# A change to a kernel

A Trainium2 kernel in Tile. Each change is traced through the code before it is run; then its result is given, and at the end why.

## The inputs

From the reference program:

~~~python
D_MODEL = 1024
BATCH = 1
SEQ = 1024
DEPTH = 1
DEC_BATCH = 8
DEC_SEQ = 8
PAST_LEN = 8192
PAGE_SIZE = 128
D_INNER = D_MODEL
HEAD_DIM = 64
N_HEADS = D_INNER // HEAD_DIM
N_GROUPS = 2
HEADS_PER_GROUP = N_HEADS // N_GROUPS
D_STATE = 128
CONV_WIDTH = 4
CONV_DIM = D_INNER + 2 * N_GROUPS * D_STATE
SSD_CHUNK = 128
D_POOL = D_MODEL // 2
POOL_WINDOWS = (2, 4, 8, 16)
N_POOL_GROUPS = len(POOL_WINDOWS)
POOL_GROUP = D_POOL // N_POOL_GROUPS
POOL_HIST = max(POOL_WINDOWS) - 1
N_BRANCHES = 2
EPS = 1e-6
IN_SPLITS = (D_INNER, CONV_DIM, N_HEADS, D_POOL, D_POOL, N_BRANCHES * D_MODEL)
D_IN_PROJ = sum(IN_SPLITS)
IN_OFFSETS = tuple(int(v) for v in np.cumsum(IN_SPLITS)[:-1])
kernel_name = 'hybrid_ssd_pool_gated_decoder_step'
F32 = jnp.float32
_first_inputs = setup_inputs
_narrow_inputs = setup_inputs
~~~

The reference program's inputs, by name, type and shape:

~~~text
x_prompt: float32 [1, 1024, 1024]
x_sample: float32 [8, 8, 1024]
state_conv: float32 [1, 8, 3, 1536]
state_ssm: float32 [1, 8, 16, 64, 128]
state_pool: float32 [1, 8, 15, 512]
norm_pre: float32 [1, 1024]
w_in: float32 [1, 1024, 5648]
conv_w: float32 [1, 4, 1536]
conv_b: float32 [1, 1536]
dt_bias: float32 [1, 16]
a_log: float32 [1, 16]
d_skip: float32 [1, 16]
ssm_norm: float32 [1, 1024]
w_branch_a: float32 [1, 1024, 1024]
pool_mix: float32 [1, 4, 128, 128]
pool_scale: float32 [1, 512]
w_branch_b: float32 [1, 512, 1024]
w_out: float32 [1, 1024, 1024]
norm_post: float32 [1, 1024]
~~~

## The kernel

This version passes the check below. Parts that the changes do not touch are left out, as marked.

~~~python
from collections import defaultdict
from contextlib import ExitStack
import concourse.bass as bass
import concourse.tile as tile
from concourse import mybir
from concourse._compat import with_exitstack
from concourse.masks import make_identity
F32 = mybir.dt.float32
F32R = mybir.dt.float32r
I32 = mybir.dt.int32
AF = mybir.ActivationFunctionType
ALU = mybir.AluOpType
D_MODEL = 1024
KD = 8
LP = 1024
DB, DS = 8, 8
NS = DB * DS
LT = LP + NS
CHUNKS = ((0, 256), (256, 640), (640, LT))
CTILES = ((0, 1), (2, 3, 4), (5, 6, 7, 8))
EPS = 1e-6
C_Z, C_X, C_B, C_C, C_DT, C_U, C_G, C_GA, C_GB = 0, 1024, 2048, 2304, 2560, 2576, 3088, 3600, 4624
WINDOWS = (2, 4, 8, 16)
HIST = 15
ZP = 13
ZQ = 8
class Slots:
    def __init__(self, pool, tag, n):
        self.pool, self.tag, self.free = pool, tag, n
@with_exitstack
def hybrid_decoder_step(
    ctx: ExitStack,
    tc: tile.TileContext,
    x_prompt, x_sample, state_conv, state_ssm, state_pool, norm_pre, w_in, conv_w, conv_b,
    dt_bias, a_log, d_skip, ssm_norm, w_branch_a, pool_mix, pool_scale, w_branch_b, w_out, norm_post,
    yp, ys, conv_p, ssm_p, pool_p, conv_s, ssm_s, pool_s,
):
    nc = tc.nc
    ctx.enter_context(tc.manual_schedule())
    cst = ctx.enter_context(tc.tile_pool(name="cst", bufs=1))
    sm = ctx.enter_context(tc.tile_pool(name="sm", bufs=6))
    zp = ctx.enter_context(tc.tile_pool(name="zp", bufs=ZP))
    rp = ctx.enter_context(tc.tile_pool(name="rp", bufs=6))
    wp = ctx.enter_context(tc.tile_pool(name="wp", bufs=2))
    dp = ctx.enter_context(tc.tile_pool(name="dp", bufs=1, space=bass.MemoryType.DRAM))
    px = ctx.enter_context(tc.tile_pool(name="px", bufs=2, space=bass.MemoryType.PSUM))
    uid = [0]
    def nm(s):
        uid[0] += 1
        return f"{s}_{uid[0]}"
    big = [Slots(zp, "z", ZP)]
    owner = {}
    def zt(shape=(128, LT), dt=F32):
        for s in big:
            if s.free:
                s.free -= 1
                t = s.pool.tile(list(shape), dt, tag=s.tag, name=nm(s.tag))
                owner[id(t)] = (s, t)
                return t
        raise AssertionError("no slot is free")
    def zfree(*ts):
        for t in ts:
            owner.pop(id(t))[0].free += 1
    def rt(n=384):
        return rp.tile([128, 512], F32, tag="r", name=nm("r"))[:, 0:n]
    def mt(shape, dt=F32):
        return sm.tile(shape, dt, tag="m", name=nm("m"))
    def ct(shape, name, dt=F32):
        return cst.tile(shape, dt, name=name)
    def bank(tag):
        return px.tile([128, 512], F32, tag=tag, name=nm(tag))
    def tiny(shape):
        return sm.tile(shape, F32, tag="t", name=nm("t"))
    def split(hi, lo, src, eng=None):
        nc.scalar.copy(hi, src)
        (eng or nc.vector).tensor_tensor(lo, src, hi.bitcast(F32), op=ALU.subtract)
    def bc(ap, n):
        return ap.unsqueeze(len(ap.shape)).to_broadcast(list(ap.shape) + [n])
    main, pe, post = [], defaultdict(list), defaultdict(list)
    def at(slot, fn, *args, key=1):
        post[slot].append((key, len(post[slot]), fn, args))
    def at_pe(slot, fn, *args):
        pe[slot].append((fn, args))
    mtags = ["m0"]
    def psum_main():
        t = mtags.pop(0)
        mtags.append(t)
        return bank(t)
    class Slab:
        def __init__(self, src, col, kn):
            self.src, self.col, self.kn = src, col, kn
        def dma(self):
            self.raw = wp.tile([128, 8, 128], F32, tag="raw", bufs=1, name=nm("raw"))
            nc.sync.dma_start(self.raw[:, 0:self.kn],
                              self.src.rearrange("(k p) e -> p k e", p=128)[:, 0:self.kn, self.col:self.col + 128])
        def conv(self, eng=None):
            self.hi = wp.tile([128, 8, 128], F32R, tag="whi", name=nm("whi"))
            self.lo = wp.tile([128, 8, 128], F32R, tag="wlo", name=nm("wlo"))
            n = self.kn
            split(self.hi[:, 0:n], self.lo[:, 0:n], self.raw[:, 0:n], eng)
        def w(self, k, p):
            return (self.lo if p == 2 else self.hi)[:, k]
    slabs = []
    def group3(slab, c, rhs):
        a, b = CHUNKS[c]
        box = {}
        def emit():
            ps = box["ps"] = psum_main()
            for k in range(slab.kn):
                for p in range(3):
                    nc.tensor.matmul(ps[:, 0:b - a], slab.w(k, p), rhs(k, p)[:, a:b], start=k == 0 and p == 0,
                                     stop=k == slab.kn - 1 and p == 2)
        main.append(emit)
        t = len(main) - 1
        if all(s is not slab for _, s in slabs):
            slabs.append((t, slab))
        return t, box
    ident = ct([128, 128], "ident")
    make_identity(nc, ident)
    rows = [x_prompt[0, 128 * t:128 * t + 128, :] for t in range(8)] + [x_sample.rearrange("b t d -> (b t) d")]
    outs = [yp[0, 128 * t:128 * t + 128, :] for t in range(8)] + [ys.rearrange("b t d -> (b t) d")]
    hp_ctx = tc.tile_pool(name="hp", bufs=1)
    hpool = hp_ctx.__enter__()
    Hhi = hpool.tile([128, KD, LT], F32R, name="Hhi")
    Hlo = hpool.tile([128, KD, LT], F32R, name="Hlo")
    def hrhs(k, p):
        return (Hlo if p == 1 else Hhi)[:, k]
    sb_ctx = tc.tile_pool(name="sb", bufs=1, side="right")
    sb = sb_ctx.__enter__()
    hst = sb.tile([128, 4, 256], F32, name="hst")
    es = sb.tile([128, 8, NS], F32, name="es")
    s0_ctx = tc.tile_pool(name="s0", bufs=1, side="right")
    s1 = s0_ctx.__enter__()
    cur = {}
    def stl(shape, tag, bufs):
        return cur["s"].tile(shape, F32, tag=tag, bufs=bufs, name=nm(tag))
    half = ct([128, 9], "half")
    nc.gpsimd.memset(half, -0.5)
    def rsqrt(dst, ssq, n, scale):
        nc.gpsimd.tensor_scalar(dst, ssq, scale, EPS, op0=ALU.mult, op1=ALU.add)
        nc.gpsimd.tensor_tensor(dst, dst, half[0:n, 0:dst.shape[1]], op=ALU.pow)
    npre = zt((128, D_MODEL))
    xts = []
    def load_x(t):
        n = 128 if t < 8 else NS
        xt = zt((128, D_MODEL))
        nc.sync.dma_start(xt[0:n], rows[t])
        xts.append(xt)
    def head_norm(t):
        n = 128 if t < 8 else NS
        xt = xts[t]
        sq = tiny([128, 1])
        rs = tiny([128, 1])
        xn = s1.tile([128, D_MODEL], F32, tag="xn", bufs=4, name=nm("xn"))
        nc.scalar.activation(xn[0:n], xt[0:n], AF.Square, accum_out=sq[0:n])
        rsqrt(rs[0:n], sq[0:n], n, 1.0 / D_MODEL)
        if t not in (3, 5, 7):
            nc.vector.scalar_tensor_tensor(xn[0:n], xt[0:n], rs[0:n], npre[0:n], op0=ALU.mult, op1=ALU.mult)
        else:
            nc.gpsimd.tensor_scalar(xn[0:n], xt[0:n], rs[0:n], None, op0=ALU.mult)
            nc.gpsimd.tensor_tensor(xn[0:n], xn[0:n], npre[0:n], op=ALU.mult)
        zfree(xt)
        return xn
    def head_T(t, xn):
        n = 128 if t < 8 else NS
        for hf in range(2):
            ps = bank("xb")
            for k in range(4):
                kk = 4 * hf + k
                nc.tensor.transpose(ps[:, k * 128:k * 128 + n], xn[0:n, kk * 128:kk * 128 + 128], ident[0:n, 0:n])
            src = ps.rearrange("p (k n) -> p k n", k=4)[:, :, 0:n]
            sl = slice(128 * t, 128 * t + n)
            split(Hhi[:, 4 * hf:4 * hf + 4, sl], Hlo[:, 4 * hf:4 * hf + 4, sl], src)
    tri = ct([128, 128], "tri")
    ones = ct([128, 128], "ones")
    btri = ct([128, 128], "btri")
    bones = ct([128, 128], "bones")
    bm = ct([64, 8], "bm")
    i2 = ct([32, 16], "i2")
    par = ct([128, 72], "par")
    dsk = ct([128, 8], "dsk")
    ba = mt([128, 2, 16])
    bias_b, na = ba[:, 0], ba[:, 1]
    histc = [sm.tile([128, 6, 24], F32, tag="hist", bufs=2, name=nm("histc")) for _ in range(2)]
    coll = ct([128, 12, 27], "coll")
    cw = lambda k, i: par[:, 12 * k + i:12 * k + i + 1]
    cb = lambda i: par[:, 48 + i:49 + i]
    sn = lambda j: par[:, 60 + j:61 + j]
    psc = lambda k: par[:, 68 + k:69 + k]
    def consts():
        nc.gpsimd.memset(ones, 1.0)
        nc.gpsimd.affine_select(tri, ones, [[1, 128]], ALU.is_ge, 0.0, base=0, channel_multiplier=-1)
        nc.gpsimd.memset(bones, 0.0)
        b64 = bones[0:64, 0:64].rearrange("p (b t) -> p b t", t=8)
        o64 = ones[0:64, 0:64].rearrange("p (b t) -> p b t", t=8)
        nc.gpsimd.affine_select(b64, o64, [[-8, 8], [0, 8]], ALU.is_ge, 0.0, base=0, channel_multiplier=1)
        nc.gpsimd.affine_select(b64, b64, [[8, 8], [0, 8]], ALU.is_ge, 0.0, base=7, channel_multiplier=-1)
        nc.gpsimd.memset(btri, 0.0)
        nc.gpsimd.tensor_tensor(btri[0:64, 0:64], bones[0:64, 0:64], tri[0:64, 0:64], op=ALU.mult)
        nc.gpsimd.tensor_copy(bm, b64[:, :, 0])
        nc.gpsimd.tensor_tensor(i2, ident[0:32, 0:16], ident[0:32, 16:32], op=ALU.add)
    pbox = {}
    def params_dma():
        prow = pbox["p"] = mt([72, 128])
        nc.sync.dma_start(prow[0:48], conv_w[0].rearrange("k (t p) -> (k t) p", p=128))
        nc.sync.dma_start(prow[48:60], conv_b[0].rearrange("(t p) -> t p", p=128))
        nc.sync.dma_start(prow[60:68], ssm_norm[0].rearrange("(t p) -> t p", p=128))
        nc.sync.dma_start(prow[68:72], pool_scale[0].rearrange("(t p) -> t p", p=128))
    def hist_dma():
        for hf in range(2):
            hr = pbox["h", hf] = s1.tile([24, 768], F32, tag="xn", bufs=4, name=nm("xn"))
            nc.sync.dma_start(hr, state_conv[0].rearrange("b k c -> (b k) c")[:, 768 * hf:768 * hf + 768])
        for q in range(2):
            nc.sync.dma_start(dsk[64 * q:64 * q + 64],
                              d_skip[0].rearrange("(j q) -> q j", q=2)[q].partition_broadcast(64),
                              allow_slow_non_contiguous=True)
        nc.sync.dma_start(bias_b, dt_bias[0].partition_broadcast(128))
        nc.sync.dma_start(na, a_log[0].partition_broadcast(128))
    def params_T():
        ps = bank("pst")
        nc.tensor.transpose(ps[:, 0:72], pbox["p"], ident[0:72, 0:72])
        nc.vector.tensor_scalar(par[:, 0:60], ps[:, 0:60], 0.5, None, op0=ALU.mult)
        nc.vector.tensor_copy(par[:, 60:72], ps[:, 60:72])
    def hist_T():
        for hf in range(2):
            ps = bank("pst")
            for i in range(6):
                nc.tensor.transpose(ps[:, 24 * i:24 * i + 24], pbox["h", hf][:, 128 * i:128 * i + 128], ident[0:24, 0:24])
            nc.vector.tensor_copy(histc[hf], ps[:, 0:144].rearrange("p (i k) -> p i k", i=6))
        nc.scalar.activation(na, na, AF.Exp)
        nc.vector.tensor_scalar(na, na, -1.0, None, op0=ALU.mult)
    X, Bt, Ct = [None] * 8, [None] * 2, [None] * 2
    class Conv:
        def __init__(self, i):
            self.i, self.slab = i, Slab(w_in[0], C_X + 128 * i, 8)
            self.R, self.A = {}, {}
        def alloc(self):
            o = self.o = zt()
            i = self.i
            if i < 8:
                X[i] = o
            elif i < 10:
                Bt[i - 8] = o
            else:
                Ct[i - 10] = o
        def group(self, c):
            t, box = group3(self.slab, c, hrhs)
            at(t + 1, self.evac, c, box, key=0)
            at(t + 2, self.taps, c, key=2)
            at(t + 3, self.fin, c, key=1)
            return t
        def evac(self, c, box):
# ... lines 253 to 259 left out
            R = self.R[c] = rt(3 + w)
# ... lines 261 to 272 left out
            A = self.A[c] = rt(w)
            nc.scalar.activation(A, R[:, 0:w], AF.Identity, bias=cb(i), scale=cw(0, i))
        def taps(self, c):
            i, R, A = self.i, self.R[c], self.A[c]
            w = A.shape[1]
            for k in range(1, 4):
                nc.vector.scalar_tensor_tensor(A, R[:, k:k + w], cw(k, i), A, op0=ALU.mult, op1=ALU.add)
        def fin(self, c):
            a, b = CHUNKS[c]
            n = min(b, LP) - a
            A = self.A[c]
            T = rt(A.shape[1])
            nc.scalar.activation(T, A, AF.Tanh)
            nc.vector.scalar_tensor_tensor(self.o[:, a:a + n], T[:, 0:n], 1.0, A[:, 0:n], op0=ALU.add, op1=ALU.mult)
            if c == 2:
                v = lambda t: bass.AP(t.tensor, t[:, n + 3:n + 4].offset, [list(t.ap[0]), [11, 8], [1, 8]])
                nc.vector.scalar_tensor_tensor(self.o[:, LP:LT].rearrange("p (b t) -> p b t", b=8), v(T), 1.0, v(A),
                                               op0=ALU.add, op1=ALU.mult)
# ... lines 291 to 294 left out
    dscr = dp.tile([2, 16, LT], F32, name="dscr")
    class DtStep:
        def load(self):
            self.raw = mt([128, 8, 16])
            nc.sync.dma_start(self.raw, w_in[0].rearrange("(k p) e -> p k e", p=128)[:, :, C_DT:C_DT + 16])
        def conv(self):
            self.st = s1.tile([128, 8, 128], F32R, tag="dst", name="dst")
            nc.gpsimd.memset(self.st.bitcast(F32), 0.0)
            split(self.st[:, :, 0:16], self.st[:, :, 16:32], self.raw)
        def group(self, c):
            a, b = CHUNKS[c]
            box = {}
            def emit():
                ps = box["ps"] = psum_main()
                for k in range(8):
                    for p in range(2):
                        nc.tensor.matmul(ps[:, 0:b - a], self.st[:, k], (Hlo if p else Hhi)[:, k, a:b],
                                         start=k == 0 and p == 0, stop=k == 7 and p == 1)
            main.append(emit)
            t = len(main) - 1
            at(t + 1, self.evac, c, box)
            if c == 2:
                at_pe(t + 2, self.tok)
                at(t + 2, self.softplus)
                at_pe(t + 4, self.cums)
                at(t + 4, self.cums_post)
                at_pe(t + 5, self.rowsT)
                at(t + 5, self.rows_post)
                at(t + 6, self.store)
            return t
        def evac(self, c, box):
            a, b = CHUNKS[c]
            if c == 0:
                self.dtr = zt((32, LT))
            nc.scalar.copy(self.dtr[:, a:b], box["ps"][0:32, 0:b - a])
        def tok(self):
            pd = self.pd = bank("pst")
            nc.vector.memset(pd[:, 0:144], 0.0)
            for t in range(9):
                n = 128 if t < 8 else NS
                nc.tensor.matmul(pd[0:n, 16 * t:16 * t + 16], self.dtr[:, 128 * t:128 * t + n], i2, start=True, stop=True)
            zfree(self.dtr)
        def softplus(self):
            self.tmp = zt((128, 5, 9, 16))
            v, tt, u, e, r = (self.tmp[:, i] for i in range(5))
            self.adt = v
# ... lines 341 to 343 left out
            nc.scalar.activation(tt, tt, AF.Exp, scale=-1.0)
            nc.vector.tensor_scalar(u, tt, 1.0, None, op0=ALU.add)
            nc.vector.tensor_scalar(e, u, 1.0, None, op0=ALU.subtract)
            nc.vector.tensor_tensor(e, tt, e, op=ALU.subtract)
            nc.vector.reciprocal(r, u)
# ... lines 349 to 353 left out
        def cums(self):
            ps = self.pc = bank("pst")
            nc.tensor.matmul(ps[:, 0:128], tri, self.adt[:, 0:8], start=True, stop=True)
            nc.tensor.matmul(ps[:, 128:144], btri, self.adt[:, 8], start=True, stop=True)
            nc.tensor.matmul(ps[:, 144:272], ones, self.adt[:, 0:8], start=True, stop=True)
            nc.tensor.matmul(ps[:, 272:288], bones, self.adt[:, 8], start=True, stop=True)
        def cums_post(self):
            ps = self.pc
            flat = lambda a: a.rearrange("p t h -> p (t h)")
            nc.vector.tensor_copy(flat(acm), ps[:, 0:144])
            nc.scalar.activation(flat(cdec), ps[:, 144:288], AF.Exp)
            nc.vector.tensor_tensor(flat(dte), ps[:, 144:288], flat(acm), op=ALU.subtract)
            nc.scalar.activation(dte, dte, AF.Exp)
        def rowsT(self):
            self.pr = [bank("pst"), bank("pst"), bank("pyo")]
            for c in range(8):
                nc.tensor.matmul(self.pr[c // 4][0:16, 128 * (c % 4):128 * (c % 4) + 128], self.adt[:, c], tri, start=True, stop=True)
            nc.tensor.matmul(self.pr[2][0:16, 0:NS], self.adt[0:64, 8], btri[0:64, 0:64], start=True, stop=True)
            zfree(self.tmp)
        def rows_post(self):
            self.act, self.eat = zt((16, LT)), zt((16, LT))
            for i, p in enumerate(self.pr):
                n = 512 if i < 2 else NS
                sl = slice(512 * i, 512 * i + n)
                nc.vector.tensor_copy(self.act[:, sl], p[0:16, 0:n])
                nc.scalar.activation(self.eat[:, sl], p[0:16, 0:n], AF.Exp)
        def store(self):
            nc.sync.dma_start(dscr[0], self.act)
            nc.sync.dma_start(dscr[1], self.eat)
            zfree(self.act, self.eat)
    BCs = {}
    class Unit:
        def __init__(self, c, u):
            self.c, self.u, self.g = c, u, u // 2
            self.cols = slice(128 * c, 128 * c + 128)
            self.hd = slice(4 * u, 4 * u + 4)
        def place(self, t):
# ... lines 391 to 394 left out
            if self.u % 2 == 0 and self.c == 0:
                at_pe(t - 4, self.bcT, 0)
                at(t - 4, self.bc_post, 0, key=3)
            at_pe(t - 2, self.xT)
# ... lines 399 to 408 left out
        def bcT(self, c, p=None):
            p = self.pb = bank("xb") if p is None else p
            cols = slice(128 * c, 128 * c + 128)
            B, C = Bt[self.g][:, cols], Ct[self.g][:, cols]
            nc.tensor.transpose(p[:, 256:384], B, ident)
            nc.tensor.matmul(p[:, 384:512], B, C, start=True, stop=True)
        def bc_post(self, c):
            p = self.pb
            BC = BCs[c, self.g] = mt([128, 2, 128])
            nc.scalar.copy(BC[:, 0], p[:, 256:384])
            nc.vector.tensor_tensor(BC[:, 1], p[:, 384:512], tri, op=ALU.mult)
        def load_a(self):
            if self.g and self.c % 5 > 2:
                q = 512 * (self.u % 2)
                self.A = smp["z"][self.c % 5 - 3][:, q:q + 512].rearrange("p (h l) -> p h l", h=4)
            else:
                self.A = stl([128, 4, 128], "sa", 6)
            nc.sync.dma_start(self.A, dscr[0, self.hd, self.cols].partition_broadcast(128))
        def load_e(self):
            if self.c:
                self.E = stl([128, 2, 128], "se", 4)
                for q in range(2):
                    src = dscr[1, self.hd, self.cols].rearrange("(i q) l -> q i l", q=2)[q]
                    nc.sync.dma_start(self.E[64 * q:64 * q + 64], src.partition_broadcast(64))
        def xT(self):
            p = self.px = bank("xb")
            for i in range(2):
                nc.tensor.transpose(p[:, 128 * i:128 * i + 128], X[2 * self.u + i][:, self.cols], ident)
            if self.u % 2 == 0 and self.c < 7:
                self.bcT(self.c + 1, p)
        def prep(self):
            if self.g and self.c % 3 == 2:
                self.XX = rt(512).rearrange("p (a h q) -> p a h q", a=2, h=4)
            else:
                self.XX = stl([128, 2, 4, 64], "sx", 4)
            XX = self.XX
            p = self.px
            nc.vector.tensor_tensor(XX[:, 0], p[:, 0:256].rearrange("p (h q) -> p h q", h=4), bc(dtv[:, self.c, self.hd], 64), op=ALU.mult)
            nc.gpsimd.tensor_tensor(XX[:, 1], XX[:, 0], bc(dte[:, self.c, self.hd], 64), op=ALU.mult)
        def decay(self):
            A = self.A
            for h in range(4):
                hh = 4 * self.u + h
                nc.scalar.activation(A[:, h], A[:, h], AF.Relu, bias=acm[:, self.c, hh:hh + 1], scale=-1.0)
            nc.scalar.activation(A, A, AF.Exp, scale=-1.0)
        def mask(self):
            A = self.A
            nc.gpsimd.tensor_tensor(A, A, BCs[self.c, self.g][:, 1].unsqueeze(1).to_broadcast([128, 4, 128]), op=ALU.mult)
        def mats(self):
            py = self.py = bank("pyo")
            XX, A = self.XX, self.A
            hs = hst[:, self.u]
            for i in range(2):
                for q in range(2):
                    nc.tensor.matmul(py[64 * q:64 * q + 64, 128 * i:128 * i + 128], XX[:, 0, 2 * i + q], A[:, 2 * i + q], start=True, stop=True)
            if self.c:
                for i in range(2):
                    nc.tensor.matmul(py[:, 256 + 128 * i:384 + 128 * i], hs[:, 128 * i:128 * i + 128], Ct[self.g][:, self.cols], start=True, stop=True)
            self.ps = bank("pst")
            nc.tensor.matmul(self.ps[:, 0:256], BCs[self.c, self.g][:, 0], XX[:, 1].rearrange("p h q -> p (h q)"), start=True, stop=True)
        def fade(self):
            if self.c:
                hv = hst[:, self.u].rearrange("p (h q) -> p h q", h=4)
                nc.gpsimd.tensor_tensor(hv, hv, bc(cdec[:, self.c, self.hd], 64), op=ALU.mult)
        def state(self):
            hs = hst[:, self.u]
            if self.c == 0:
                nc.vector.tensor_copy(hs, self.ps[:, 0:256])
            else:
                nc.vector.tensor_tensor(hs, hs, self.ps[:, 0:256], op=ALU.add)
        def out(self):
            py = self.py
            if self.c:
                E = self.E
                nc.vector.tensor_tensor(E, py[:, 256:512].rearrange("p (i l) -> p i l", i=2), E, op=ALU.mult)
                nc.vector.tensor_tensor(E, py[:, 0:256].rearrange("p (i l) -> p i l", i=2), E, op=ALU.add)
            for i in range(2):
                j = 2 * self.u + i
                xv = X[j][:, self.cols]
                nc.vector.scalar_tensor_tensor(xv, xv, dsk[:, j:j + 1], self.E[:, i] if self.c else py[:, 128 * i:128 * i + 128],
                                               op0=ALU.mult, op1=ALU.add)
        def endT(self):
            p = self.pe = bank("pst")
            for i in range(2):
                nc.tensor.transpose(p[:, 128 * i:128 * i + 128], hst[:, self.u, 128 * i:128 * i + 128], ident)
        def end(self):
            so = mt([128, 2, 128])
            nc.vector.tensor_copy(so, self.pe[:, 0:256].rearrange("p (i n) -> p i n", i=2))
            u = self.u
            dst = ssm_p[0, 0].rearrange("h p n -> (h p) n")[256 * u:256 * u + 256].rearrange("(i r) n -> r i n", i=2)
            nc.sync.dma_start(dst, so)
    SC = slice(LP, LT)
    smp = {}
    zs = ct([128, 8, NS], "zs")
    def common_a():
        for q in range(2):
            src = dscr[1, :, SC].rearrange("(i q) l -> q i l", q=2)[q]
            nc.sync.dma_start(es[64 * q:64 * q + 64], src.partition_broadcast(64))
        M = smp["M"] = zt((64, 16, NS))
        nc.sync.dma_start(M, dscr[0, :, SC].partition_broadcast(64))
    def common_b():
        M = smp["M"]
        nc.vector.tensor_tensor(M, M, bc(acm[0:64, 8], NS), op=ALU.subtract)
        nc.vector.tensor_scalar(M, M, 0.0, None, op0=ALU.min)
    def common_c():
        nc.scalar.activation(smp["M"], smp["M"], AF.Exp)
    def common_pe(g):
        p = smp["p"] = bank("pst")
        nc.tensor.transpose(p[0:64, 0:128], Bt[g][:, SC], ident)
        nc.tensor.matmul(p[0:64, 128:192], Bt[g][:, SC], Ct[g][:, SC], start=True, stop=True)
    def common_post(g):
        p, M = smp["p"], smp["M"]
        bst = smp["B", g] = ct([64, 128], f"bst{g}")
        nc.scalar.copy(bst, p[0:64, 0:128])
        cm = mt([64, 64])
        nc.vector.tensor_tensor(cm, p[0:64, 128:192], btri[0:64, 0:64], op=ALU.mult)
        mg_ = M[:, 8 * g:8 * g + 8]
        nc.gpsimd.tensor_tensor(mg_, mg_, cm.unsqueeze(1).to_broadcast([64, 8, NS]), op=ALU.mult)
    def pad_c(g):
        cs = smp["C", g] = hst[:, g].rearrange("p (b t) -> p b t", b=8)
        nc.gpsimd.memset(cs, 0.0)
        nc.gpsimd.tensor_copy(cs[:, :, 0:8], Ct[g][:, SC].rearrange("p (b t) -> p b t", b=8))
    class Pair:
        def __init__(self, j):
            self.j, self.g = j, j // 4
# ... lines 534 to 547 left out
        def load(self):
            j = self.j
            zv = lambda i: smp["z"][i][:, 0:1024].rearrange("p (b n) -> p b n", b=8)
            self.h0 = zv(j % 6 - 4) if j % 6 > 3 else stl([128, 8, 128], "h0", 4)
            self.hT = zv(2) if j % 3 == 2 else None
            nc.sync.dma_start(self.h0, state_ssm[0, :, 2 * j:2 * j + 2].rearrange("b h p n -> (h p) b n"))
        def bk(self):
            K, B = stl([96, 2, 4, 128], "bk", 1), mt([64, 2, 128], F32R)
            K = smp["K"] = K.bitcast(F32R)
            split(B[:, 0], B[:, 1], smp["B", self.g])
            for hf in range(2):
                r = slice(32 * hf, 32 * hf + 32)
                m = bc(bm[r, 4 * hf:4 * hf + 4], 128)
                for i, (eng, w) in enumerate(((nc.gpsimd, 0), (nc.vector, 1), (nc.gpsimd, 0))):
                    eng.tensor_tensor(K[32 * i:32 * i + 32, hf], B[r, w].bitcast(F32).unsqueeze(1).to_broadcast([32, 4, 128]), m, op=ALU.mult)
        def T(self):
            self.pt = [bank("xb"), bank("xb")]
            for b in range(8):
                nc.tensor.transpose(self.pt[b // 4][:, 128 * (b % 4):128 * (b % 4) + 128], self.h0[:, b], ident)
        def xT(self):
            p = self.px = bank("pst")
            for i in range(4):
                nc.tensor.transpose(p[0:64, 128 * i:128 * i + 128], X[self.j + i][:, SC], ident)
        def xprep(self):
            x0 = smp["x0", self.g] = rt(512)[0:64]
            x1 = rt(512)[0:64]
            S = smp["xs"] = smp["z"][3][0:96, 0:1024].rearrange("p (a x) -> p a x", a=2)
# ... lines 575 to 583 left out
        def prep(self):
            j = self.j
            if self.hT is None:
                self.hT = stl([128, 8, 128], "hT", 2)
            hT = self.hT
            for hf in range(2):
                nc.scalar.copy(hT[:, 4 * hf:4 * hf + 4], self.pt[hf].rearrange("p (b n) -> p b n", b=4))
            dec = es[:, j].rearrange("p (b t) -> p b t", t=8)[:, :, 7]
            nc.gpsimd.tensor_tensor(self.h0, self.h0, bc(dec, 128), op=ALU.mult)
        def mats(self):
            j, cs = self.j, smp["C", self.g]
            py = self.py = bank("pyo")
            for b in range(8):
                c = b % 4
                nc.tensor.matmul(py[32 * c:32 * c + 32, 128 * (b // 4):128 * (b // 4) + 128], cs[:, b], self.hT[:, b],
                                 start=True, stop=True, tile_position=(0, 32 * c))
            self.pn = [bank("pst"), bank("pst")]
            for hf in range(2):
                nc.tensor.matmul(self.pn[hf], smp["xs"][:, hf, 128 * (j % 4):128 * (j % 4) + 128],
                                 smp["K"][:, hf].rearrange("p b n -> p (b n)"), start=True, stop=True)
        def evac(self):
            self.y2 = mt([128, 256])
            nc.scalar.copy(self.y2, self.py[:, 0:256])
        def state(self):
            for hf in range(2):
                hv = self.h0[:, 4 * hf:4 * hf + 4].rearrange("p b n -> p (b n)")
                nc.vector.tensor_tensor(hv, hv, self.pn[hf], op=ALU.add)
        def fold(self):
            j, py = self.j, self.py
            for q in range(2):
                nc.tensor.matmul(py[64 * q:64 * q + 64, 256:320], smp["x0", self.g][:, 64 * (2 * (j % 4) + q):64 * (2 * (j % 4) + q) + 64],
                                 smp["M"][:, 2 * j + q], start=True, stop=True)
            pick = ident.rearrange("p (b t) -> p b t", t=32)[:, :, 0:8]
            for hf in range(2):
                nc.tensor.matmul(py[:, 320 + 32 * hf:352 + 32 * hf], self.y2[:, 128 * hf:128 * hf + 128], pick, start=True, stop=True)
        def out(self):
            j, py = self.j, self.py
            tm = mt([128, NS])
            xv = X[j][:, SC]
            nc.vector.tensor_tensor(tm, py[:, 320:384], es[:, j], op=ALU.mult)
            nc.vector.tensor_tensor(tm, py[:, 256:320], tm, op=ALU.add)
            nc.vector.scalar_tensor_tensor(xv, xv, dsk[:, j:j + 1], tm, op0=ALU.mult, op1=ALU.add)
        def store(self):
            j = self.j
            nc.sync.dma_start(ssm_s[0, :, 2 * j:2 * j + 2].rearrange("b h p n -> (h p) b n"), self.h0)
    class ZTile:
        def __init__(self, j):
            self.j, self.slab = j, Slab(w_in[0], C_Z + 128 * j, 8)
        def group(self, c):
            t, box = group3(self.slab, c, hrhs)
            at(t + 1, self.gate, c, box, key=2)
            return t
        def gate(self, c, box):
            a, b = CHUNKS[c]
            n = min(b, LP) - a
            ps = box["ps"]
            T = rt(b - a)
            nc.scalar.activation(T, ps[:, 0:b - a], AF.Tanh, scale=0.5)
            nc.vector.scalar_tensor_tensor(T[:, 0:n], T[:, 0:n], 1.0, ps[:, 0:n], op0=ALU.add, op1=ALU.mult)
            xv = X[self.j][:, a:a + n]
            nc.vector.scalar_tensor_tensor(xv, xv, 0.5, T[:, 0:n], op0=ALU.mult, op1=ALU.mult)
            if c == 2:
                nc.vector.scalar_tensor_tensor(zs[:, self.j], T[:, n:n + NS], 1.0, ps[:, n:n + NS], op0=ALU.add, op1=ALU.mult)
    yhl = {}
    class Norm:
        def __init__(self, g):
            self.g = g
        def place(self, sq, rs, sc):
            for c in range(3):
                at(sq[c], self.squares, c, key=3)
                at_pe(sq[c] + 1, self.sums, c)
                at(sq[c] + 1, self.collect, c, key=0)
            at(rs, self.rstd, key=1)
            for c in range(3):
                at_pe(sc[c][0], self.spread, c)
                at(sc[c][0], self.scale, c, key=3)
        def squares(self, c):
            a, b = CHUNKS[c]
            s = self.s = rt(b - a)
            nc.scalar.activation(s, X[4 * self.g][:, a:b], AF.Square)
            for i in range(1, 4):
                q = rt(b - a)
                nc.scalar.activation(q, X[4 * self.g + i][:, a:b], AF.Square)
                nc.vector.tensor_tensor(s, s, q, op=ALU.add)
        def sums(self, c):
            a, b = CHUNKS[c]
            self.p = bank("pst")
            for i, t in enumerate(CTILES[c]):
                n = 128 if t < 8 else NS
                nc.tensor.matmul(self.p[0:n, t:t + 1], self.s[:, 128 * i:128 * i + n], ones[:, 0:1], start=True, stop=True)
        def collect(self, c):
            if c == 0:
                self.rs = tiny([128, 9])
                nc.vector.memset(self.rs[64:128, 8:9], 1.0)
            t = CTILES[c]
            m = t[-1] if c == 2 else t[-1] + 1
            nc.vector.tensor_copy(self.rs[:, t[0]:m], self.p[:, t[0]:m])
            if c == 2:
                nc.vector.tensor_copy(self.rs[0:64, 8:9], self.p[0:64, 8:9])
        def rstd(self):
            rs = self.rs
            rsqrt(rs, rs, 128, 1.0 / 512)
        def spread(self, c):
            p = self.pb = bank("xb")
            for i, t in enumerate(CTILES[c]):
                n = 128 if t < 8 else NS
                nc.tensor.matmul(p[:, 128 * i:128 * i + n], self.rs[0:n, t:t + 1].to_broadcast([n, 128]), ident[0:n, 0:n], start=True, stop=True)
        def scale(self, c):
            a, b = CHUNKS[c]
            g4 = range(4 * self.g, 4 * self.g + 4)
            v = {}
            for j in list(g4) + [None]:
                if j is not None:
                    if c == 0:
                        yhl[j] = (zt(dt=F32R), zt(dt=F32R))
                    v[j] = rt(b - a)
                    nc.vector.scalar_tensor_tensor(v[j], X[j][:, a:b], sn(j), self.pb[:, 0:b - a], op0=ALU.mult, op1=ALU.mult)
                    if c == 2:
                        zfree(X[j])
                p = 4 * self.g + 3 if j is None else j - 1
                if p in v:
                    split(yhl[p][0][:, a:b], yhl[p][1][:, a:b], v[p])
    mg = [None] * 8
    def yrhs(k0):
        return lambda k, p: yhl[k0 + k][1 if p == 1 else 0]
    def branch_a0(m):
        slab = Slab(w_branch_a[0, 0:512], 128 * m, 4)
        def fin(c, box):
            a, b = CHUNKS[c]
            if c == 0:
                mg[m] = zt()
            nc.vector.tensor_copy(mg[m][:, a:b], box["ps"][:, 0:b - a])
        for c in range(3):
            t, box = group3(slab, c, yrhs(0))
            at(t + 1, fin, c, box, key=2)
    sgs = {}
    def gate_a(m):
        slab = Slab(w_in[0], C_GA + 128 * m, 8)
        def fin(c, box):
            a, b = CHUNKS[c]
            if m == 0 and c == 0:
                sgs["z"] = zt()
            s = sgs[m, c] = rt(b - a) if m else sgs["z"][:, a:b]
            nc.scalar.activation(s, box["ps"][:, 0:b - a], AF.Sigmoid)
        for c in range(3):
            t, box = group3(slab, c, hrhs)
            at(t + 1, fin, c, box, key=2)
        return t
    def branch_a1(m):
        slab = Slab(w_branch_a[0, 512:1024], 128 * m, 4)
        def fin(c, box):
            a, b = CHUNKS[c]
            v = mg[m][:, a:b]
            nc.vector.tensor_tensor(v, box["ps"][:, 0:b - a], v, op=ALU.add)
            nc.vector.tensor_tensor(v, v, sgs[m, c], op=ALU.mult)
            if m == 0 and c == 2:
                zfree(sgs["z"])
        for c in range(3):
            t, box = group3(slab, c, yrhs(4))
            at(t + 1, fin, c, box, key=2)
        return t
    inv = ct([128, 4, 16], "inv")
    pool = {}
    def pool_setup():
        pr = pool["r"] = zt((120, 512))
        nc.sync.dma_start(pr, state_pool[0].rearrange("b k c -> (b k) c"))
        pi = mt([128, 16], I32)
        pf = mt([128, 16])
        nc.gpsimd.iota(pi, [[1, 16]], base=1, channel_multiplier=0)
        nc.gpsimd.tensor_copy(pf, pi)
        for k, w in enumerate(WINDOWS):
            nc.vector.tensor_scalar(inv[:, k], pf, float(w), None, op0=ALU.min)
        nc.vector.reciprocal(inv, inv)
    def pool_T():
        p = bank("pst")
        for k in range(4):
            nc.tensor.transpose(p[:, 120 * k:120 * k + 120], pool["r"][:, 128 * k:128 * k + 128], ident[0:120, 0:120])
        for k in range(0, 4, 2):
            h = sm.tile([128, 2, 120], F32, tag="hist", bufs=2, name=nm("histp"))
            nc.vector.tensor_copy(h, p[:, 120 * k:120 * k + 240].rearrange("p (k n) -> p k n", k=2))
            pool["h", k], pool["h", k + 1] = h[:, 0], h[:, 1]
        zfree(pool["r"])
    yb = {}
    class Pool:
        def __init__(self, k):
            self.k, self.w = k, WINDOWS[k]
            self.us, self.gs = Slab(w_in[0], C_U + 128 * k, 8), Slab(w_in[0], C_G + 128 * k, 8)
            self.sg = None
        def u_groups(self):
            for c in range(3):
                t, box = group3(self.us, c, hrhs)
                if c == 0:
                    at(t, self.load, key=5)
                    at(t + 2, self.mixw)
                at(t + 1, self.windows, c, box, key=2)
                if c == 2:
                    at_pe(t + 4, self.stT)
                    at(t + 4, self.st, key=2)
            return t
        def load(self):
            self.raw = mt([128, 128])
            nc.sync.dma_start(self.raw, pool_mix[0, self.k])
        def mixw(self):
            self.pm = mt([128, 2, 128], F32R)
            split(self.pm[:, 0], self.pm[:, 1], self.raw)
        def windows(self, c, box):
            k, w, ps = self.k, self.w, box["ps"]
            a, b = CHUNKS[c]
            n = min(b, LP) - a
            if c == 0:
                self.hi, self.lo = zt(dt=F32R), zt(dt=F32R)
            hi, lo = self.hi, self.lo
            U = rt(HIST + n)
# ... lines 797 to 810 left out
            while s < w:
                e = 2 * s - 1
                T = rt(HIST + n)
                nc.vector.tensor_tensor(T[:, e:], S[:, e:], S[:, e - s:HIST + n - s], op=ALU.add)
                S = T
# ... lines 816 to 824 left out
            if c == 2:
                S, s = Us, 1
                while s < w:
                    e = 2 * s - 1
                    T = mt([128, 8, 23])
                    nc.vector.tensor_tensor(T[:, :, e:], S[:, :, e:], S[:, :, e - s:23 - s], op=ALU.add)
                    S = T
# ... lines 832 to 836 left out
        def stT(self):
            p = self.p = bank("pst")
            nc.tensor.transpose(p[0:HIST, 0:128], self.U[:, 384:384 + HIST], ident)
            nc.tensor.transpose(p[0:120, 128:256], self.cs.rearrange("p b t -> p (b t)"), ident)
        def st(self):
            o, k, p = mt([120, 2, 128]), self.k, self.p
            nc.scalar.copy(o[0:HIST, 0], p[0:HIST, 0:128])
            nc.scalar.copy(o[:, 1], p[0:120, 128:256])
            nc.sync.dma_start(pool_p[0, 0, :, 128 * k:128 * k + 128], o[0:HIST, 0])
            nc.sync.dma_start(pool_s[0].rearrange("b t c -> (b t) c")[:, 128 * k:128 * k + 128], o[:, 1])
        def g_groups(self):
            for c in range(3):
                t, box = group3(self.gs, c, hrhs)
                at(t + 1, self.silu, c, box, key=1)
            return t
        def silu(self, c, box):
            a, b = CHUNKS[c]
            if c == 0:
                self.sg = zt()
            nc.scalar.activation(self.sg[:, a:b], box["ps"][:, 0:b - a], AF.Silu)
        def mix_groups(self):
            box = {}
            def emit():
                for c, (a, b) in enumerate(CHUNKS):
                    ps = box[c] = psum_main()
                    for p in range(3):
                        nc.tensor.matmul(ps[:, 0:b - a], self.pm[:, 1 if p == 2 else 0], (self.lo if p == 1 else self.hi)[:, a:b],
                                         start=p == 0, stop=p == 2)
            main.append(emit)
            t = len(main) - 1
            at(t + 1, self.out, box, key=1)
            return t
        def out(self, box):
            k = self.k
            zfree(self.hi, self.lo)
            yb[k] = (zt(dt=F32R), zt(dt=F32R))
            for c, (a, b) in enumerate(CHUNKS):
                v = self.sg[:, a:b]
                nc.vector.scalar_tensor_tensor(v, box[c][:, 0:b - a], psc(k), v, op0=ALU.mult, op1=ALU.mult)
                split(yb[k][0][:, a:b], yb[k][1][:, a:b], v)
            zfree(self.sg)
    sgb = [None] * 8
    def gate_b(m):
        slab = Slab(w_in[0], C_GB + 128 * m, 8)
        def fin(c, box):
            a, b = CHUNKS[c]
            if c == 0:
                sgb[m] = zt()
            nc.scalar.activation(sgb[m][:, a:b], box["ps"][:, 0:b - a], AF.Sigmoid)
        for c in range(3):
            t, box = group3(slab, c, hrhs)
            at(t + 1, fin, c, box, key=2)
        return t
    mhl = [None] * 8
    def branch_b(m):
        slab = Slab(w_branch_b[0], 128 * m, 4)
        def fin(c, box):
            a, b = CHUNKS[c]
            v, s = mg[m][:, a:b], sgb[m][:, a:b]
            nc.vector.tensor_tensor(s, box["ps"][:, 0:b - a], s, op=ALU.mult)
            nc.vector.tensor_tensor(v, v, s, op=ALU.add)
            if c == 2:
                zfree(sgb[m])
        for c in range(3):
            t, box = group3(slab, c, lambda k, p: yb[k][1 if p == 1 else 0])
            at(t + 1, fin, c, box, key=2)
        return t
    def msplit(m):
        hi, lo = zt(dt=F32R), zt(dt=F32R)
        split(hi, lo, mg[m])
        mhl[m] = (hi, lo)
        zfree(mg[m])
    cv = [Conv(i) for i in range(12)]
    xns = {}
    def norm_T(t):
        if t + 2 < 9:
            xns[t + 2] = head_norm(t + 2)
        if t + 4 < 9:
            load_x(t + 4)
        head_T(t, xns[t])
    load_x(0)
    nc.sync.dma_start(npre, norm_pre[0].partition_broadcast(128))
    load_x(1)
    cv[0].slab.dma()
    load_x(2)
    load_x(3)
    params_dma()
    xns[0] = head_norm(0)
    xns[1] = head_norm(1)
    norm_T(0)
    cv[0].slab.conv()
    cv[1].slab.dma()
    norm_T(1)
    seq0 = []
    for c in range(3):
        for i in range(2):
            seq0.append(cv[i].group(c))
    at_pe(1, norm_T, 2)
    at_pe(1, cv[1].slab.conv)
    at_pe(1, params_T)
    at_pe(2, norm_T, 3)
    at_pe(2, norm_T, 4)
    at_pe(3, norm_T, 5)
    at_pe(3, norm_T, 6)
    at_pe(4, hist_T)
    at_pe(4, norm_T, 7)
    at_pe(4, norm_T, 8)
    at(0, cv[8].slab.dma, key=5)
    at(0, consts, key=9)
    dts = DtStep()
    at(3, dts.load, key=5)
    at(2, hist_dma, key=5)
    at(5, zfree, npre, key=9)
    at(5, dts.conv, key=5)
    for c in range(3):
        dts.group(c)
    for i in (8, 10, 2, 3):
        for c in range(3):
            cv[i].group(c)
    p2 = len(main)
    for i in (9, 11, 4, 5, 6, 7):
        for c in range(3):
            cv[i].group(c)
    for n in range(16):
        Unit(n // 2, n % 2).place(p2 + 3 + n)
    at(15, common_a, key=6)
    at(16, common_b, key=6)
    at(18, common_c, key=6)
    at_pe(20, common_pe, 0)
    at(20, common_post, 0, key=6)
    at_pe(p2 + 10, common_pe, 1)
    at(p2 + 10, common_post, 1, key=6)
    def reuse(g):
        zfree(Bt[g], Ct[g])
        if g == 0:
            smp["z"] = [zt(), zt()]
        else:
            smp["z"] += [zt(), zt(dt=F32R)]
    at(p2 + 19, pad_c, 0, key=8)
    at(p2 + 19, reuse, 0, key=9)
    p3 = len(main)
    at(p3 + 4, pad_c, 1, key=8)
    zts = [ZTile(j) for j in range(8)]
    for j in range(4):
        for c in range(3):
            zts[j].group(c)
# ... lines 983 to 985 left out
    def open_s():
        s0_ctx.__exit__(None, None, None)
        cur["c"] = tc.tile_pool(name="s1", bufs=1, side="right")
        cur["s"] = cur["c"].__enter__()
    at(9, open_s, key=9)
    def swap_s():
        cur["c"].__exit__(None, None, None)
        smp["ctx"] = tc.tile_pool(name="s2", bufs=1, side="right")
        cur["s"] = smp["ctx"].__enter__()
        reuse(1)
# ... lines 996 to 1000 left out
    def gate_s(j):
        xv = X[j][:, SC]
        nc.vector.scalar_tensor_tensor(xv, xv, 0.5, zs[:, j], op0=ALU.mult, op1=ALU.mult)
# ... lines 1004 to 1006 left out
    def end_s():
        smp["ctx"].__exit__(None, None, None)
        sb_ctx.__exit__(None, None, None)
        zfree(smp["M"], *smp["z"])
        zq = ctx.enter_context(tc.tile_pool(name="zq", bufs=ZQ, side="right"))
        big.append(Slots(zq, "q", ZQ))
# ... lines 1013 to 1016 left out
    def tags(*t):
        mtags[:] = list(t)
    at(p5, tags, "m0", "pyo", key=9)
    for m in range(8):
        branch_a0(m)
# ... lines 1022 to 1029 left out
    def free_y(g):
        for j in range(4 * g, 4 * g + 4):
            zfree(*yhl[j])
    at(p6 - 1, free_y, 0, key=9)
    p7 = len(main)
    def conv_state(hf):
        p0, p1 = bank("xb"), bank("xb")
        so = zt((27, 768))
        for i in range(6):
            dst = (p0 if i < 4 else p1)
            nc.tensor.transpose(dst[0:27, 128 * (i % 4):128 * (i % 4) + 128], coll[:, 6 * hf + i], ident)
        nc.scalar.copy(so[:, 0:512], p0[0:27])
        nc.scalar.copy(so[:, 512:768], p1[0:27, 0:256])
        sl = slice(768 * hf, 768 * hf + 768)
        nc.sync.dma_start(conv_p[0, 0, :, sl], so[0:3])
        nc.sync.dma_start(conv_s[0].rearrange("b k c -> (b k) c")[:, sl], so[3:27])
        zfree(so)
    at(p7 - 1, free_y, 1, key=9)
    at_pe(p7, conv_state, 0)
    at_pe(p7 + 1, conv_state, 1)
    at(p7 - 8, pool_setup, key=5)
    at_pe(p7 - 4, pool_T)
    pls = [Pool(k) for k in range(4)]
    pls[0].u_groups()
# ... lines 1054 to 1073 left out
    p9 = len(main)
    Whi, Wlo, wraw = [None] * 8, [None] * 8, {}
    tbox = {}
    def open_t():
        hp_ctx.__exit__(None, None, None)
        tp = tbox["p"] = ctx.enter_context(tc.tile_pool(name="tp", bufs=1))
        for k in range(8):
            Whi[k] = tp.tile([128, D_MODEL], F32R, name=f"wohi{k}")
            Wlo[k] = tp.tile([128, D_MODEL], F32R, name=f"wolo{k}")
    def wo_dma(k):
        wraw[k] = [rt(512), rt(512)]
        for e in range(2):
            nc.sync.dma_start(wraw[k][e], w_out[0, 128 * k:128 * k + 128, 512 * e:512 * e + 512])
    def wo_conv(k):
        for e in range(2):
            es_ = slice(512 * e, 512 * e + 512)
            split(Whi[k][:, es_], Wlo[k][:, es_], wraw[k][e])
    at(p8, open_t, key=0)
    for k in range(2):
        at(p8, wo_dma, k, key=4)
# ... lines 1094 to 1099 left out
    def free_yb():
        for k in range(4):
            zfree(*yb[k])
    at(p9 - 1, free_yb, key=9)
    for m in range(3, 8):
        at(p9, msplit, m, key=9)
    npost = {}
    def npost_dma():
        npost["t"] = zt((128, D_MODEL))
        nc.sync.dma_start(npost["t"], norm_post[0].partition_broadcast(128))
    at(p9, npost_dma, key=10)
    class Out:
        def __init__(self, t):
            self.t = t
            self.off = 0 if t < 8 else 64
            self.r = slice(self.off, self.off + (128 if t < 8 else NS))
        def mats(self, e, box, ks):
            a = 128 * self.t - self.off
            if 0 in ks:
                box["ps"] = psum_main()
            for k in ks:
                for lh, rh in ((0, Whi), (1, Whi), (0, Wlo)):
                    nc.tensor.matmul(box["ps"], mhl[k][lh][:, a:a + 128], rh[k][:, 512 * e:512 * e + 512],
                                     start=k == 0 and lh == 0 and rh is Whi, stop=k == 7 and rh is Wlo)
        def tail(self, t, e, box):
            at(t + 1, self.half, e, box, key=1)
            if e:
                at(t + 1, self.fin, key=2)
        def place(self):
            for e in range(2):
                box = {}
                main.append(lambda e=e, box=box: self.mats(e, box, range(8)))
                t = len(main) - 1
                if e == 0:
                    at(t, self.load, key=5)
                self.tail(t, e, box)
        def load(self):
            self.x = zt((128, D_MODEL))
            nc.sync.dma_start(self.x[self.r], rows[self.t])
        def half(self, e, box):
            r = self.r
            if e == 0:
                self.o, self.sq, self.rs = zt((128, D_MODEL)), tiny([128, 2]), tiny([128, 1])
            es_ = slice(512 * e, 512 * e + 512)
            ps = box["ps"]
            nc.scalar.activation(self.o[r, es_], ps[r], AF.Square, accum_out=self.sq[r, e:e + 1])
            nc.vector.tensor_tensor(self.o[r, es_], ps[r], npost["t"][r, es_], op=ALU.mult)
        def fin(self):
            r, rs, sq = self.r, self.rs, self.sq
            nc.gpsimd.tensor_tensor(rs[r], sq[r, 0:1], sq[r, 1:2], op=ALU.add)
            nc.gpsimd.tensor_scalar(rs[r], rs[r], 1.0 / D_MODEL, EPS, op0=ALU.mult, op1=ALU.add)
            nc.gpsimd.tensor_tensor(rs[r], rs[r], half[r, 0:1], op=ALU.pow)
            for e in range(2):
                es_ = slice(512 * e, 512 * e + 512)
                nc.vector.scalar_tensor_tensor(self.o[r, es_], self.o[r, es_], rs[r], self.x[r, es_], op0=ALU.mult, op1=ALU.add)
                nc.sync.dma_start(outs[self.t][:, es_], self.o[r, es_])
            zfree(self.x, self.o)
    ot = [Out(t) for t in range(9)]
    boxes = [(o, e, {}) for o in ot[:2] for e in range(2)]
    for ks in (range(3), range(3, 8)):
        main.append(lambda ks=ks: [o.mats(e, box, ks) for o, e, box in boxes])
    for o, e, box in boxes:
        if e == 0:
            at(p9 + 1, o.load, key=5)
        o.tail(p9 + 1, e, box)
    at(p9 - 1, tags, "m0", "pyo", "xb", "pst", key=9)
    for t in range(2, 9):
        ot[t].place()
# ... lines 1168 to 1175 left out
        for fn, args in pe[t]:
# ... lines 1177 to 1179 left out
        for _, _, fn, args in sorted(post[t], key=lambda x: x[:2]):
            fn(*args)
_INS = ['x_prompt', 'x_sample', 'state_conv', 'state_ssm', 'state_pool', 'norm_pre', 'w_in', 'conv_w', 'conv_b',
        'dt_bias', 'a_log', 'd_skip', 'ssm_norm', 'w_branch_a', 'pool_mix', 'pool_scale', 'w_branch_b', 'w_out', 'norm_post']
_OUTS = [((1, 1024, 1024), 'float32'), ((8, 8, 1024), 'float32'), ((1, 1, 3, 1536), 'float32'),
         ((1, 1, 16, 64, 128), 'float32'), ((1, 1, 15, 512), 'float32'), ((1, 8, 3, 1536), 'float32'),
         ((1, 8, 16, 64, 128), 'float32'), ((1, 8, 15, 512), 'float32')]
def kernel(**inputs):
# ... lines 1188 to 1194 left out
    for name in _INS:
        a = _np.ascontiguousarray(inputs[name])
        arrays[f"in_{name}_dram"] = a
        args.append(nc.dram_tensor(f"in_{name}_dram", a.shape, _mybir.dt.from_np(a.dtype), kind="ExternalInput").ap())
    for i, (shape, dtype) in enumerate(_OUTS):
        dt = _mybir.dt.from_np(_np.dtype(dtype))
        args.append(nc.dram_tensor(f"out_{i}_dram", shape, dt, kind="ExternalOutput").ap())
# ... lines 1202 to 1206 left out
~~~

## The check

Each version is built for the chip and then run in the instruction-level simulator with its race detector on. The run must end, and the outputs must be finite and agree with the reference within bounds. A version can fail by a data race, a semaphore race, a deadlock, NaN or inf, wrong values, a read of memory that it has not written, or a refusal by the build. The simulator fills memory that was never written with NaN and refuses most reads of bytes that still belong to an earlier tile. Tile gives a tile its slot at its first write; tiles of one tag take their slots in the order in which the code first writes them, while other ready work may be reordered; a deadlock over slots is found when the kernel is built.

## Change 1, to the kernel above

~~~diff
--- before.py
+++ after.py
@@ -89,8 +89,8 @@
     class Slab:
         def __init__(self, src, col, kn):
             self.src, self.col, self.kn = src, col, kn
-        def dma(self):
-            self.raw = wp.tile([128, 8, 128], F32, tag="raw", bufs=1, name=nm("raw"))
+        def dma(self, raw=None):
+            self.raw = wp.tile([128, 8, 128], F32, tag="raw", bufs=1, name=nm("raw")) if raw is None else raw
             nc.sync.dma_start(self.raw[:, 0:self.kn],
                               self.src.rearrange("(k p) e -> p k e", p=128)[:, 0:self.kn, self.col:self.col + 128])
         def conv(self, eng=None):
@@ -154,17 +154,13 @@
         xn = s1.tile([128, D_MODEL], F32, tag="xn", bufs=4, name=nm("xn"))
         nc.scalar.activation(xn[0:n], xt[0:n], AF.Square, accum_out=sq[0:n])
         rsqrt(rs[0:n], sq[0:n], n, 1.0 / D_MODEL)
-        if t not in (3, 5, 7):
-            nc.vector.scalar_tensor_tensor(xn[0:n], xt[0:n], rs[0:n], npre[0:n], op0=ALU.mult, op1=ALU.mult)
-        else:
-            nc.gpsimd.tensor_scalar(xn[0:n], xt[0:n], rs[0:n], None, op0=ALU.mult)
-            nc.gpsimd.tensor_tensor(xn[0:n], xn[0:n], npre[0:n], op=ALU.mult)
+        nc.vector.scalar_tensor_tensor(xn[0:n], xt[0:n], rs[0:n], npre[0:n], op0=ALU.mult, op1=ALU.mult)
         zfree(xt)
         return xn
     def head_T(t, xn):
         n = 128 if t < 8 else NS
         for hf in range(2):
-            ps = bank("xb")
+            ps = bank(("xb", "pyo", "pst")[t % 3])
             for k in range(4):
                 kk = 4 * hf + k
                 nc.tensor.transpose(ps[:, k * 128:k * 128 + n], xn[0:n, kk * 128:kk * 128 + 128], ident[0:n, 0:n])
@@ -908,39 +904,39 @@
         zfree(mg[m])
     cv = [Conv(i) for i in range(12)]
     xns = {}
-    def norm_T(t):
-        if t + 2 < 9:
-            xns[t + 2] = head_norm(t + 2)
-        if t + 4 < 9:
-            load_x(t + 4)
+    raw1 = zt()
+    def A(t):
+        xns[t] = head_norm(t)
+    def B(t):
         head_T(t, xns[t])
     load_x(0)
     nc.sync.dma_start(npre, norm_pre[0].partition_broadcast(128))
     load_x(1)
+    load_x(2)
     cv[0].slab.dma()
-    load_x(2)
     load_x(3)
+    cv[1].slab.dma(raw1[:, 0:1024].rearrange("p (k e) -> p k e", k=8))
+    for t in range(4, 9):
+        load_x(t)
     params_dma()
-    xns[0] = head_norm(0)
-    xns[1] = head_norm(1)
-    norm_T(0)
-    cv[0].slab.conv()
-    cv[1].slab.dma()
-    norm_T(1)
+    A(0)
+    A(1)
+    B(0)
+    A(2)
+    B(1)
+    cv[0].slab.conv(nc.gpsimd)
+    A(3)
+    B(2)
     seq0 = []
     for c in range(3):
         for i in range(2):
             seq0.append(cv[i].group(c))
-    at_pe(1, norm_T, 2)
-    at_pe(1, cv[1].slab.conv)
-    at_pe(1, params_T)
-    at_pe(2, norm_T, 3)
-    at_pe(2, norm_T, 4)
-    at_pe(3, norm_T, 5)
-    at_pe(3, norm_T, 6)
-    at_pe(4, hist_T)
-    at_pe(4, norm_T, 7)
-    at_pe(4, norm_T, 8)
+    at_pe(1, cv[1].slab.conv, nc.gpsimd)
+    for slot, fn, t in ((1, A, 4), (1, B, 3), (2, A, 5), (2, B, 4), (2, A, 6), (2, B, 5), (3, A, 7), (3, B, 6), (4, A, 8), (4, B, 7), (4, B, 8)):
+        at_pe(slot, fn, t)
+    at_pe(3, params_T)
+    at_pe(5, hist_T)
+    at(1, zfree, raw1, key=9)
     at(0, cv[8].slab.dma, key=5)
     at(0, consts, key=9)
     dts = DtStep()
~~~

### Trace

1. The diff, in order.
   - `Slab.dma(raw=None)`: takes an external staging buffer in place of the `raw` tag (1 buffer).
   - `head_norm`: tiles 3, 5 and 7 use the Vector form too, on `xn`, `xt`, `rs`, `npre`.
   - `head_T`: PSUM tag is `("xb", "pyo", "pst")[t % 3]`, where it was always `"xb"`.
   - `raw1 = zt()`: one more `z` slot. `norm_T` becomes `A` (norm) and `B` (transpose).
   - Start: all nine `load_x` calls are issued early. `cv[1].slab.dma` goes to `raw1[:, 0:1024]`, and `cv[0].slab.conv` gets `nc.gpsimd`.
   - Slot schedule: `cv[1].slab.conv` on gpsimd at pe 1; A/B calls at pe 1 to 4; `params_T` moves from pe 1 to pe 3, `hist_T` from pe 4 to pe 5; `raw1` is freed at slot 1, key 9.

2. Staging buffer. `raw1` is (128, 1088) F32. Its first 1024 columns rearranged with k=8 give [128, 8, 128], which is the shape `dma` and `conv` index with `kn` = 8. The DMA writes all 8 slices before `conv` reads `self.raw[:, 0:n]`. The tile is F32, like the old `raw`. Shape and dtype agree.

3. Do the `z` slots run out? `npre` 1, `raw1` 1, `xts` 9: 11 of `ZP = 13`. `A(0)` to `A(3)` each `zfree(xt)`, leaving 7. At pe 1 `A(4)` leaves 6; any outputs allocated for `cv[0]` and `cv[1]` add at most 2. `raw1` leaves at slot 1, key 9, after its only reader at pe 1. The count never exceeds 11, so the assertion in `zt` is not reached.

4. The `raw` tag has one buffer. `cv[0]` takes it, and `cv[8].slab.dma` at post slot 0 takes it next. The readers of `cv[0]`'s tile are in `cv[0].slab.conv(nc.gpsimd)`, emitted before any slot. Neither the scalar copy nor the gpsimd subtract depends on `cv[8]`. No cycle arises, and `cv[1]` no longer competes for that buffer.

5. Gpsimd legality in `split`. The operands are `lo`, `src` and `hi.bitcast(F32)`, all SBUF for the two slabs. The Trainium skill's PSUM page bars GpSimd from PSUM; neither call has a PSUM operand. In `head_T`, where `src` is PSUM, `eng` is None and Vector does the subtract. Legal.

6. The `xn` tag, 4 buffers. First writes run 0, 1, 2, 3, 4, 5, 6, h0, h1, 7, 8.
   - Start: with A(0), A(1), B(0), A(2), B(1), A(3), B(2), only tile 3 remains.
   - pe 1: A(4) makes {3, 4}; B(3) leaves {4}.
   - pe 2: A(5), B(4), A(6), B(5) leaves {6}.
   - post 2: `hist_dma` makes {6, h0, h1}.
   - pe 3: A(7) makes 4 live; B(6) leaves 3.
   - pe 4: A(8) makes 4 live; B(7) and B(8) leave {h0, h1}.
   - pe 5: `hist_T` reads them. 

   Four is the maximum and four buffers exist, so no slot wait points at its own successor.

7. PSUM tags in `head_T`. `px` has 2 buffers per tag, and the tags are `m0`, `xb`, `pyo`, `pst`: 8 banks in total, as before. t = 0 uses xb, 1 uses pyo, 2 uses pst, 4 uses pyo, 8 uses pst. Each bank's readers are the scalar copy and Vector subtract emitted in the same call, and the slot is reused only after them. Each transpose writes up to 128 columns at offset `k * 128`, four within 512. No conflict.

8. Are the transposed inputs ready for the matmuls? Chunk 0 covers columns 0 to 255, tiles 0 and 1: B(0) and B(1) come before slot 0. Chunk 1, columns 256 to 639, needs tiles 2, 3 and 4 at main 2: B(2) at the start, B(3) at pe 1, B(4) at pe 2. Chunk 2 needs tiles 5 to 8 at main 4: B(5) at pe 2, B(6) at pe 3, B(7) and B(8) at pe 4. This rests on pe preceding main within a slot. Two lines between them are left out, but `cv[1].slab.conv` at pe 1 must precede main 1 in both versions. All columns are written first.

9. Does moving `hist_T` break a reader? The first chunk 2 group of `cv[0]` is main 4 (`seq0` gives t = 0, 1, 2, 3, 4, 5), and its `evac` is at post 5. `hist_T` is at pe 5, and the driver runs `for fn, args in pe[t]` before the sorted `post[t]`. Parts of `evac` are left out, but any read of `histc` there comes after the write. `na` and `bias_b` are used by later work. Closed.

10. Does moving `params_T` break a reader? Its writes are the only ones to `par`:
    `nc.vector.tensor_scalar(par[:, 0:60], ps[:, 0:60], 0.5, ...)` and `nc.vector.tensor_copy(par[:, 60:72], ps[:, 60:72])`.
    The readers are `cw`, `cb`, `sn` and `psc`. In the printed end of `evac`:
    `nc.scalar.activation(A, R[:, 0:w], AF.Identity, bias=cb(i), scale=cw(0, i))`.
    For `cv[0]`, c = 0, the group index is t = 0 and `at(t + 1, self.evac, c, box, key=0)` places it at post 1. `cb(0)` is `par[:, 48:49]` and `cw(0, 0)` is `par[:, 0:1]`.
    The old order was pe 1 (`params_T`), then post 1 (`evac`). The new order is post 1 (`evac`), post 2 (`evac` of `cv[1]`, and `taps` of `cv[0]` reading `cw(1..3, 0)`), then pe 3 (`params_T`).
    The read of `par` is emitted two slots before its first write.

11. Could something still order the write first? `par = ct([128, 72], "par")` only declares the tile; `params_dma` writes `prow`, not `par`. `consts` writes `ones`, `tri`, `bones`, `btri`, `bm` and `i2`, not `par`. Dependencies follow the traced order, so the later Vector write becomes a write after the read, and reordering cannot supply the value. `ct` has one buffer per name, and no earlier write has given `par` its bytes. The activation's bias and scale columns are therefore unwritten memory.

12. Weighing. Slot counts, PSUM tags, the `raw1` view and the `hist_T` move all close. The remaining fault is certain on every schedule: `evac` for `cv[0]`, chunk 0, reads `par[:, 48:49]` and `par[:, 0:1]` at slot 1, while `params_T` first writes them at slot 3. It should surface as a read of never-written memory, before any NaN can travel to an output through `A`, `Tanh` and `X[0]`.

Verdict before the run: it reads memory that it has not written, or goes out of bounds (chance of passing: 3 in 100).

### Result

The version read memory that it had not written, or went out of bounds.

~~~text
RuntimeError: Attempt to read data for sbuf tensor par_104 (id: 19) accessed memory that's uninitialized
~~~

## Trying a fix

Step 10 found it. The message names `par_104`, the tile `par` whose bias and scale columns `evac` reads at post 1, while `at_pe(3, params_T)` writes it two slots later. A repair has to put `params_T` back at pe 1, ahead of that read.

~~~diff
--- before.py
+++ after.py
@@ -935,5 +935,5 @@
     for slot, fn, t in ((1, A, 4), (1, B, 3), (2, A, 5), (2, B, 4), (2, A, 6), (2, B, 5), (3, A, 7), (3, B, 6), (4, A, 8), (4, B, 7), (4, B, 8)):
         at_pe(slot, fn, t)
-    at_pe(3, params_T)
+    at_pe(1, params_T)
     at_pe(5, hist_T)
     at(1, zfree, raw1, key=9)
~~~

`params_T` is now traced after `cv[1].slab.conv`, `A(4)` and `B(3)` at pe 1, and before `evac` at post 1, so every reader of `par` follows both writes. It takes one of two `pst` banks, after `B(2)`, whose readers are already traced. The `z` count stays at 11 of 13 and `xn` at 4 of 4. The remaining risk is a second fault, likely only in left-out slot code or in the moved `hist_T`. Chance of passing: 90 in 100.

The patched version passed the check.

The pass confirms that restoring `at_pe(1, params_T)` cures the fault for the check; it was not run on a chip. The patch gives up one part of the change, the move of `params_T` to pe 3, and keeps the rest. The sentence that a repair "has to put `params_T` back at pe 1" is too strict: any place traced after `params_dma()` and before that read orders the write first, the start among them. The forecast's "stays at 11 of 13" is false beyond the opening: `X`, `Bt`, `Ct` and `smp["M"]` later hold 13 slots.

## Why change 1 failed

Dependencies follow the written order, so a write traced after a read can only be ordered behind it. The rule comes from the traced code and the check; `ct` declares `par` without writing it. Before the change, `params_T` at pe 1 was traced ahead of the `post[1]` functions, which protected every reader.

A chip, not run, would be harmed: by the code, it would scale and bias the first convolution chunk with leftover SBUF bytes.

The trace in hindsight. The forecast before the first run was right, and by the real cause. Steps 10 and 11 decided it.

Step 3 says "The count never exceeds 11". That holds at the start only: later `X` holds 8 tiles, `Bt` 2, `Ct` 2 and `smp["M"]` 1, which makes 13, after `raw1` and `npre` are freed. Step 8 says "Two lines between them are left out"; the marker gives three, 1177 to 1179.

Step 8's order of pe before main rests on those lines, and step 9's `histc` reader on left-out parts of `evac`. The patched version keeps `at_pe(5, hist_T)`, `raw1` and the rotated `head_T` tags, so those doubts are settled for the check.

To carry over. When a schedule table moves a function that writes a shared constant tile, compare its new place in the traced order with that of the first reader of what it writes, including readers that reach the tile through small lambdas such as `cw` and `cb`.
